# A change to a kernel

A Trainium2 kernel in Tile. Each change is traced through the code before it is run; then its result is given, and at the end why.

## The inputs

From the reference program:

~~~python
D_MODEL = 1024
BATCH = 1
SEQ = 128
DEPTH = 2
DEC_BATCH = 1
DEC_SEQ = 512
PAST_LEN = 128
GRID_W = 64
MIX_W = D_MODEL // 2
N_BRANCH = 4
H_A = 4
DK_A = MIX_W // H_A
DV_A = MIX_W // H_A
W_B = MIX_W
LRU_BLOCKS = 8
LRU_BW = W_B // LRU_BLOCKS
LRU_C = 8.0
H_C = 4
DK_C = MIX_W // H_C
DV_C = MIX_W // H_C
H_D = 4
DK_D = MIX_W // H_D
DV_D = MIX_W // H_D
W_D = MIX_W
CONV_K = 4
CONV_LEFT = 2
CHUNK = 64
CHUNK_D = 16
ROPE_BASE = 10000.0
EPS = 1e-6
IN_SIZES = (MIX_W, MIX_W, MIX_W, MIX_W,
            MIX_W, MIX_W,
            MIX_W, MIX_W, MIX_W, MIX_W, 2 * H_C, 2 * H_C,
            MIX_W, 2 * MIX_W, MIX_W, MIX_W,
            N_BRANCH * D_MODEL)
IN_COLS = sum(IN_SIZES)
kernel_name = 'bidir_hybrid_retention_rglru_gdn_hgrn2_prefix_ctx'
_first_inputs = setup_inputs
_narrow_inputs = setup_inputs
~~~

The reference program's inputs, by name, type and shape:

~~~text
x_prompt: float32 [1, 128, 1024]
x_sample: float32 [1, 512, 1024]
state_ret: float32 [1, 2, 2, 4, 128, 128]
state_lru: float32 [1, 2, 2, 512]
state_gdn: float32 [1, 2, 2, 4, 128, 128]
state_hgrn: float32 [1, 2, 2, 4, 128, 128]
c: float32 [1, 1024]
c_ctx: float32 [1024]
norm_g: float32 [2, 1024]
w_mod: float32 [2, 1024, 3072]
b_mod: float32 [2, 3072]
w_in: float32 [2, 1024, 11792]
ret_decay: float32 [2, 2, 4]
lru_conv_w: float32 [2, 4, 512]
lru_conv_b: float32 [2, 512]
lru_gate_w: float32 [2, 2, 2, 8, 64, 64]
lru_gate_b: float32 [2, 2, 2, 512]
lru_lambda: float32 [2, 2, 512]
gdn_conv_w: float32 [2, 4, 1536]
gdn_a_log: float32 [2, 2, 4]
gdn_dt_bias: float32 [2, 2, 4]
gdn_norm_g: float32 [2, 128]
hgrn_lb: float32 [2, 2, 512]
hgrn_norm_g: float32 [2, 128]
w_branch: float32 [2, 4, 512, 1024]
w_out: float32 [2, 1024, 1024]
final_norm_g: float32 [1024]
~~~

## The kernel

This version passes the check below. Parts that the changes do not touch are left out, as marked.

~~~python
import math
from contextlib import ExitStack
import concourse.bass as bass
import concourse.tile as tile
from concourse import mybir
from concourse._compat import with_exitstack
import concourse._compat as _compat
def _warn_once_fixed(msg, *args, **kwargs):
    kwargs.pop("level", None)
_compat.warn_once_per_call_stack = _warn_once_fixed
_compat.log.warn_once_per_call_stack = _warn_once_fixed
try:
    import concourse.bass as _b
    _b.log.warn_once_per_call_stack = _warn_once_fixed
except Exception:
    pass
F32 = mybir.dt.float32
F32R = mybir.dt.float32r
I32 = mybir.dt.int32
AF = mybir.ActivationFunctionType
OP = mybir.AluOpType
DEPTH = 2
D = 1024
KD = 8
SC, SS = 128, 512
T = SC + SS
NT = T // 128
H = 4
HALVES = ((0, 256), (256, T))
EPS = 1e-6
PADW = 2 + SC + 3 + SS + 1
CONVW = SC + 3 + SS
GRID_W = 64
SEC = {}
# ... lines 35 to 40 left out
COLT = [(n, i) for n in ('aq', 'ak', 'av', 'az', 'bx', 'bz', 'cq', 'ck', 'cv', 'cz',
                         'dq', 'df', 'di', 'dz', 'mg')
        for i in range({'df': 8, 'mg': 32}.get(n, 4))]
CIDX = {c: j for j, c in enumerate(COLT)}
PAR = {}
# ... lines 46 to 52 left out
NPAR = _p + 8
CON = {}
# ... lines 55 to 60 left out
NCON = _c
def conv_off(t):
    return 0 if t == 0 else SC + 3 + 128 * (t - 1)
@with_exitstack
def hybrid_kernel(ctx: ExitStack, tc: tile.TileContext, I, O):
    nc = tc.nc
    V, G, A, PE = nc.vector, nc.gpsimd, nc.scalar, nc.tensor
    cp = ctx.enter_context(tc.tile_pool(name="consts", bufs=1))
    wp = ctx.enter_context(tc.tile_pool(name="weights", bufs=1))
    up = ctx.enter_context(tc.tile_pool(name="work", bufs=1))
    psp = ctx.enter_context(tc.tile_pool(name="psum", bufs=1, space=bass.MemoryType.PSUM))
    dr = ctx.enter_context(tc.tile_pool(name="scratch", bufs=1, space=bass.MemoryType.DRAM))
    NU = 39
    QW, QL, QS = nc.sync, nc.sync, nc.sync
    def U(shape=None, dt=F32, name="u"):
        if shape is None:
            shape = [128, T]
        return up.tile(shape, dt, tag="u", name=name, bufs=NU)
    NPU = 9
    def UP(shape=None, dt=F32, name="p"):
        return up.tile([128, T] if shape is None else shape, dt, tag="pu", name=name, bufs=NPU)
    def M2():
        t = psp.tile([128, 1024], F32, tag="m2", name="m2", bufs=2)
        return t[:, :T]
    def M1():
        return psp.tile([128, 512], F32, tag="m1", name="m1", bufs=2)
    def t3(ap, n=NT):
        return ap.rearrange("p (t c) -> p t c", t=n)
    def ts(t):
        return slice(128 * t, 128 * t + 128)
    cs0 = cp.tile([128, KD, 2], F32, name="cs0")
    nc.sync.dma_start(cs0, I['ccol'])
    par = cp.tile([128, NPAR], F32, name="par")
    nc.sync.dma_start(par, I['params'])
    ident = cp.tile([128, 128], F32, name="ident")
    con = cp.tile([128, NCON], F32, name="con")
    lvm = cp.tile([128, 7, 128], I32, name="lvm")
    def K(name):
        a, w = CON[name]
        return con[:, a:a + w]
    def P(name, l, i=0, n=None):
        a, w = PAR[name]
        if n is None:
            n = w
        return par[:, a + l * w + i:a + l * w + i + n]
    def PB(name):
        a, w = PAR[name]
        return par[:, a:a + DEPTH * w]
    ones = cp.tile([128, 128], F32, name="ones")
    V.memset(ones, 1.0)
    mhalf = cp.tile([128, 1], F32, name="mhalf")
    V.memset(mhalf, -0.5)
    def small(w, name):
        return cp.tile([128, w], F32, name=name)
    scr = [cp.tile([128, 48], F32, name=f"scr{i}") for i in range(4)]
    def atanh2(out, z, w):
        z2, p = scr[2][:, :w], scr[3][:, :w]
        V.tensor_mul(z2, z, z)
        V.tensor_scalar(p, z2, 1.0 / 17, None, op0=OP.mult)
        for k in (15, 13, 11, 9, 7, 5, 3):
            V.scalar_tensor_tensor(p, p, 1.0 / k, z2, op0=OP.add, op1=OP.mult)
        V.scalar_tensor_tensor(p, p, 1.0, z, op0=OP.add, op1=OP.mult)
        V.tensor_scalar(out, p, 2.0, None, op0=OP.mult)
    def softplus(out, x, w):
        a, b = scr[0][:, :w], scr[1][:, :w]
        V.tensor_scalar(a, x, -1.0, None, op0=OP.mult)
        V.tensor_tensor(b, a, x, op=OP.min)
        A.activation(a, b, AF.Exp)
        V.tensor_scalar(b, a, 2.0, None, op0=OP.add)
        V.reciprocal(b, b)
        V.tensor_mul(a, a, b)
        atanh2(b, a, w)
        V.scalar_tensor_tensor(out, x, 0.0, b, op0=OP.max, op1=OP.add)
    lg, cpos, cneg, gbh, ea, ha, hb, hbn, ghg, ghh = (small(w, n) for n, w in (
        ('lg', 16), ('cpos', 16), ('cneg', 16), ('gbh', 32), ('ea', 16), ('ha', 16), ('hb', 16), ('hbn', 16), ('ghg', 2), ('ghh', 2)))
    sLt, sW = cp.tile([128, 1024], F32, name="sLt"), cp.tile([128, 1024], F32, name="sW")
    sX, sT = sW[:, :512], sW[:, 512:]
    def prepare():
# ... lines 139 to 168 left out
        for l in range(DEPTH):
            V.tensor_sub(le[:, 8 * l:8 * l + 8], lbp[l], lm)
        A.activation(le, le, AF.Exp)
        V.tensor_add(lr, le[:, :8], le[:, 8:])
        V.reciprocal(lr, lr)
# ... lines 174 to 184 left out
    x_dr = dr.tile([KD, 128, T], F32, name="x_dr")
    br_dr = [[[dr.tile([128, T], F32, name=f"br{l}{b}{i}") for i in range(4)] for b in range(4)]
             for l in range(DEPTH)]
    gc_dr = [dr.tile([40, 128], F32, name=f"gc{l}") for l in range(DEPTH)]
    wcnt = [0]
    def load_w(src, nk=8, m=128):
        raw = wp.tile([128, 8, 128], F32, tag="wraw", name="wraw", bufs=3)
        hi = wp.tile([128, 8, 128], F32R, tag="whi", name="whi", bufs=2)
        lo = wp.tile([128, 8, 128], F32R, tag="wlo", name="wlo", bufs=2)
        QW.dma_start(raw[:, :nk, :m], src)
        A.activation(hi[:, :nk, :m], raw[:, :nk, :m], AF.Copy)
        G.tensor_sub(lo[:, :nk, :m], raw[:, :nk, :m], hi[:, :nk, :m].bitcast(F32))
        return hi, lo
    def product(hi, lo, rh, rl, evac, nk=8, k0=0, m=128, halves=HALVES):
        for a, b in halves:
            ps = psp.tile([128, 512], F32, tag="pj", name="pj", bufs=2)
            n = 0
            for k in range(nk):
                for w, r in ((hi, rh), (hi, rl), (lo, rh)):
                    PE.matmul(ps[:m, :b - a], w[:, k0 + k, :m], r[k][:, a:b],
                              start=(n == 0), stop=(n == 3 * nk - 1))
                    n += 1
            evac(ps[:m, :b - a], a, b)
    def split(src, hi, lo):
        A.activation(hi, src, AF.Copy)
        G.tensor_sub(lo, src, hi.bitcast(F32))
    def ev_copy(dst, scale=None):
        def f(ps, a, b):
            if scale is None:
                A.activation(dst[:, a:b], ps, AF.Copy)
            else:
                A.activation(dst[:, a:b], ps, AF.Copy, scale=scale)
        return f
    def ev_pad(dst):
        def f(ps, a, b):
            if a == 0:
                G.memset(dst[:, 0:2], 0.0)
                G.memset(dst[:, 2 + SC:5 + SC], 0.0)
                G.memset(dst[:, PADW - 1:PADW], 0.0)
                A.activation(dst[:, 2:2 + SC], ps[:, :SC], AF.Copy)
                A.activation(dst[:, 5 + SC:5 + b], ps[:, SC:], AF.Copy)
            else:
                A.activation(dst[:, 5 + a:5 + b], ps, AF.Copy)
        return f
    def ev_silu2(dst):
        def f(ps, a, b):
            A.activation(dst[:, a:b], ps, AF.Tanh, scale=0.5)
            V.scalar_tensor_tensor(dst[:, a:b], dst[:, a:b], 1.0, ps, op0=OP.add, op1=OP.mult)
        return f
    def ev_tanh(dst):
        def f(ps, a, b):
            A.activation(dst[:, a:b], ps, AF.Tanh, scale=0.5)
        return f
    def transposes(src_of, n=NT):
        ps = M2()
        for t in range(n):
            PE.transpose(ps[:, ts(t)], src_of(t), ident)
        return ps
    def inv_norm(src3, scale, eps, name):
        ss = up.tile([128, NT], F32, tag="ss", name="ss", bufs=6)
        junk = up.tile([128, 128], mybir.dt.bfloat16, tag="junk", name="junk", bufs=2)
        for t in range(NT):
            A.activation(junk, src3[:, t, :], AF.Square, accum_out=ss[:, t:t + 1])
        V.tensor_scalar(ss, ss, scale, eps, op0=OP.mult, op1=OP.add)
        rs = up.tile([128, NT], F32, tag="rs", name=name, bufs=6)
        G.tensor_tensor(rs, ss, mhalf.to_broadcast([128, NT]), op=OP.pow)
        return rs
    def finish(pso, z2, gcol, eps, dst):
        o = U(name="fo")
        A.activation(o, pso, AF.Copy)
        rs = inv_norm(t3(o), 1.0 / 128, eps, "ors")
        dg = U(name="fdg")
        G.tensor_tensor(t3(dg), ident[:, None, :].to_broadcast([128, NT, 128]),
                        rs[:, :, None].to_broadcast([128, NT, 128]), op=OP.mult)
        yield
        ps = M2()
        for t in range(NT):
            PE.matmul(ps[:, ts(t)], o[:, ts(t)], dg[:, ts(t)], start=True, stop=True)
        br = U(name="fbr")
        V.scalar_tensor_tensor(br, ps, gcol, z2, op0=OP.mult, op1=OP.mult)
        nc.sync.dma_start(dst, br)
        yield
    def stream_stat(ss, n):
        st = M1()
        for t in range(n):
            PE.matmul(st[:, t:t + 1], ss[:, ts(t)], ones[:, 0:1], start=True, stop=True)
        v = up.tile([128, NT], F32, tag="ss", name="nv", bufs=6)
        V.tensor_scalar(v[:, :n], st[:, :n], 1.0 / D, EPS, op0=OP.mult, op1=OP.add)
        rs = up.tile([128, NT], F32, tag="rs", name="nrs", bufs=6)
        G.tensor_tensor(rs[:, :n], v[:, :n], mhalf.to_broadcast([128, n]), op=OP.pow)
        dg = U(name="ndg")
        V.tensor_tensor(t3(dg[:, :128 * n], n), ident[:, None, :].to_broadcast([128, n, 128]),
                        rs[:, :n, None].to_broadcast([128, n, 128]), op=OP.mult)
        return dg
    def stream_bc(dg, n):
        ps = M1()
        for t in range(n):
            PE.matmul(ps[:, ts(t)], ones, dg[:, ts(t)], start=True, stop=True)
        return ps[:, :128 * n]
    def sum_sq(x, ss, first):
        n = x.shape[-1]
        if first:
            A.activation(ss[:, :n], x, AF.Square)
        else:
            sq = U(name="sq")
            A.activation(sq[:, :n], x, AF.Square)
            V.tensor_add(ss[:, :n], ss[:, :n], sq[:, :n])
    mod = [cp.tile([128, 24, 2], F32, name=f"mod{l}") for l in range(DEPTH)]
    macc = [cp.tile([128, 24, 4], F32, name=f"macc{l}") for l in range(DEPTH)]
    csil = cp.tile([128, KD, 2], F32, name="csil")
    gsc = [cp.tile([128, KD, 2], F32, name=f"gsc{l}") for l in range(DEPTH)]
    def cond_silu():
        cs = []
        for g in range(2):
            for a in range(2):
                c, t = U([128, 512], name="cbc"), U([128, 512], name="cth")
                nc.sync.dma_start(c, I['cvec'][:, g, 512 * a:512 * a + 512])
                A.activation(t, c, AF.Tanh, scale=0.5)
                V.scalar_tensor_tensor(c, t, 1.0, c, op0=OP.add, op1=OP.mult)
                cs.append(c)
        return cs
    def mod_dots(l, cs, c):
        for a in range(2):
            w = UP([128, 512], name="wm")
            QW.dma_start(w, I['w_mod'][l, c, :, 512 * a:512 * a + 512])
            for g in range(2):
                junk = up.tile([128, 512], mybir.dt.bfloat16, tag="mjunk", name="mjunk", bufs=1)
                V.scalar_tensor_tensor(junk, w, 1.0, cs[2 * g + a], op0=OP.mult, op1=OP.mult,
                                       accum_out=macc[l][:, c, 2 * g + a:2 * g + a + 1])
    def modulation(l, cs, lo, hi):
# ... lines 315 to 323 left out
        if lo <= 8 and hi >= 16:
            V.scalar_tensor_tensor(gsc[l], mod[l][:, 8:16], 1.0,
                                   P('norm_g', l)[:, :, None].to_broadcast([128, KD, 2]),
                                   op0=OP.add, op1=OP.mult)
        if hi == 24:
            V.tensor_scalar(mod[l][:, 16:24], mod[l][:, 16:24], 0.5, None, op0=OP.mult)
    def h_part(l, k, x, rb, a, b, hh, hl):
        hk = U(name="hk")
        V.tensor_tensor(hk[:, a:b], x[:, a:b], rb, op=OP.mult)
        for g, (s0, s1) in enumerate(((0, SC), (SC, T))):
            p, q = max(a, s0), min(b, s1)
            if p < q:
                A.activation(hk[:, p:q], hk[:, p:q], AF.Identity, scale=gsc[l][:, k, g:g + 1],
                             bias=mod[l][:, k, g:g + 1])
        if k % 2:
            V.tensor_copy(hh[:, a:b], hk[:, a:b])
        else:
            A.activation(hh[:, a:b], hk[:, a:b], AF.Copy)
        (G if k % 2 else V).tensor_sub(hl[:, a:b], hk[:, a:b], hh[:, a:b].bitcast(F32))
    def h_tiles():
        return [U(dt=F32R, name="hh") for _ in range(KD)], [U(dt=F32R, name="hl") for _ in range(KD)]
    def first_h():
        A.activation(csil, cs0, AF.Tanh, scale=0.5)
        V.scalar_tensor_tensor(csil, csil, 1.0, cs0, op0=OP.add, op1=OP.mult)
        xs, sst = [], [U(name="ss") for _ in HALVES]
        for k in range(KD):
            xt = U(name="x0")
            nc.sync.dma_start(xt, I['xT'][k])
            for i, (a, b) in enumerate(HALVES):
                sum_sq(xt[:, a:b], sst[i], k == 0)
            xs.append(xt)
            if k == 0:
                nc.sync.dma_start(ident, I['ident'])
                cs = cond_silu()
        dgs = [stream_stat(sst[i], (b - a) // 128) for i, (a, b) in enumerate(HALVES)]
        rbs = [stream_bc(dgs[i], (b - a) // 128) for i, (a, b) in enumerate(HALVES)]
        hh, hl = h_tiles()
        ps = M2()
        acc = macc[0]
        for k in range(KD):
            w = wp.tile([128, KD, 128], F32, tag="wraw", name="wm", bufs=3)
            QW.dma_start(w, I['w_shift'][k])
            for j in range(KD):
                PE.matmul(ps[:, 2 * k:2 * k + 2], w[:, j, :], csil[:, j, :], start=(j == 0), stop=(j == KD - 1))
            V.scalar_tensor_tensor(mod[0][:, k], ps[:, 2 * k:2 * k + 2], 0.5,
                                   P('b_mod', 0, k, 1).to_broadcast([128, 2]), op0=OP.mult, op1=OP.add)
            mod_dots(0, cs, 8 + k)
            av = acc[:, 8 + k].rearrange("p (g a) -> p g a", a=2)
            m = mod[0][:, 8 + k]
            V.tensor_tensor(m, av[:, :, 0], av[:, :, 1], op=OP.add)
            V.scalar_tensor_tensor(m, m, 0.5, P('b_mod', 0, 8 + k, 1).to_broadcast([128, 2]), op0=OP.mult, op1=OP.add)
            V.scalar_tensor_tensor(gsc[0][:, k], m, 1.0, P('norm_g', 0, k, 1).to_broadcast([128, 2]),
                                   op0=OP.add, op1=OP.mult)
            for i, (a, b) in enumerate(HALVES):
                h_part(0, k, xs[k], rbs[i], a, b, hh[k], hl[k])
        return hh, hl
    def layer(l, hh, hl):
        def proj(name, i, evac):
            hi, lo = load_w(I['w_in'][l, CIDX[name, i]])
            product(hi, lo, hh, hl, evac)
        gg = {}
        def gdn_gates():
            hi, lo = load_w(I['w_ab'][l], m=16)
            cab = UP([16, T], name="cab")
            product(hi, lo, hh, hl, ev_copy(cab), m=16)
            ps = M1()
# ... lines 390 to 392 left out
            def sm(name):
                return up.tile([128, NT, 8], F32, tag=name, name=name, bufs=1)
# ... lines 395 to 399 left out
            def fl(x):
                return x.rearrange("p t c -> p (t c)")
# ... lines 402 to 425 left out
        def gc_rows(d, h):
            R = U(name="R")
            src = gc_dr[l]
            nc.sync.dma_start(t3(R), bass.AP(tensor=src.tensor, offset=src.offset + (d * 4 + h) * 128,
                                             ap=[[0, 128], [1024, NT], [1, 128]]))
            return R
        def conv(xp, wcol, dst, bias=None):
            if bias is None:
                V.tensor_scalar(dst[:, :CONVW], xp[:, :CONVW], wcol(0), None, op0=OP.mult)
            else:
                V.tensor_scalar(dst[:, :CONVW], xp[:, :CONVW], wcol(0), bias, op0=OP.mult, op1=OP.add)
            for j in (1, 2, 3):
                V.scalar_tensor_tensor(dst[:, :CONVW], xp[:, j:j + CONVW], wcol(j), dst[:, :CONVW],
                                       op0=OP.mult, op1=OP.add)
        def gdn_in(h, S):
            for j, nm in enumerate(('ck', 'cq', 'cv')):
                xp = UP([128, PADW], name="xp")
                proj(nm, h, ev_pad(xp))
                yield
                S[nm] = xp
        def gdn_conv(h, S, nm):
            cs = U([128, PADW], name="cs")
            widx = {'cq': 0, 'ck': 4, 'cv': 8}[nm] + h
            conv(S.pop(nm), lambda j: P('gconv_w', l, 12 * j + widx, 1), cs)
            th = U([128, PADW], name="cth")
            A.activation(th[:, :CONVW], cs[:, :CONVW], AF.Tanh, scale=0.5)
            V.scalar_tensor_tensor(cs[:, :CONVW], th[:, :CONVW], 1.0, cs[:, :CONVW], op0=OP.add, op1=OP.mult)
            return cs
        def gdn_prep(h, S):
# ... lines 455 to 471 left out
            for d in range(2):
                R = gc_rows(d, h)
# ... lines 474 to 501 left out
        def gdn_solve(h, S):
            l_dr = dr.tile([2, 20, 1024], F32, tag="l_dr", name="l_dr", bufs=2)
# ... lines 504 to 519 left out
            for i in range(31):
                n, m = 31 - i, i // 2 + 1
                tv = sT[:, :m * n].rearrange("p (c r) -> p c r", r=n)
                V.tensor_tensor(tv, X3[:, :m, i:i + 1].to_broadcast([128, m, n]),
                                L3[:, i:i + 1, i + 1:].to_broadcast([128, m, n]), op=OP.mult)
                V.tensor_tensor(X3[:, :m, i + 1:], X3[:, :m, i + 1:], tv, op=OP.subtract)
                if i % 8 == 7:
                    yield
            xr = up.tile([128, 512], F32, tag="sxr", name="sxr", bufs=1)
            A.activation(xr[64:], sX[64:, ::-1], AF.Copy)
            d_dr = dr.tile([2, 20, 1024], F32, tag="d_dr", name="d_dr", bufs=2)
            for d in range(2):
                for q in range(2):
                    src = (sX if d == 0 else xr)[64 * d + 32 * q:64 * d + 32 * q + 20]
                    par_ = q if d == 0 else 1 - q
                    dst = bass.AP(tensor=d_dr.tensor, offset=d_dr.offset + d * 20480 + 32 * par_,
                                  ap=[[1024, 20], [64, 16], [1, 32]])
# ... lines 537 to 539 left out
        def gdn_inv(h, S, d):
            d_dr = S['d_dr']
            ct = up.tile([128, NT, 32], F32, tag="dcmp", name="dct", bufs=4)
            nc.sync.dma_start(ct, bass.AP(tensor=d_dr.tensor, offset=d_dr.offset + d * 20480,
                                          ap=[[32, 128], [4096, NT], [1, 32]]))
            cn = up.tile([128, NT, 32], F32, tag="dcmp", name="dcn", bufs=4)
            V.transpose(cn.rearrange("p t c -> p (t c)"), ct.rearrange("p t c -> p (t c)"))
            full = []
            for cmp_ in (ct, cn):
                f = U(name="dfull")
                G.tensor_tensor(f.rearrange("p (t b c) -> p t b c", t=NT, b=4),
                                cmp_[:, :, None, :].to_broadcast([128, NT, 4, 32]),
                                K('bm')[:, None, :, None].to_broadcast([128, NT, 4, 32]), op=OP.mult)
                full.append(f)
            yield
            Dt, Dn = full
# ... lines 556 to 581 left out
        def gdn_chain(h, S):
            kn, kt, vt = S['kn'], S['kt'], S['vt']
            SH, VN, QE = {}, {}, {}
            for d in range(2):
                SH[d] = U(name="gS")
                VN[d] = U(name="gvn")
                R = gc_rows(d, h)
                A.activation(R, R, AF.Exp)
                QE[d] = U(name="qe")
                G.tensor_tensor(QE[d], S['qn'], R, op=OP.mult)
            nc.sync.dma_start(SH[0][:, ts(1)], I['state_gdn'][l, 0, h])
            nc.sync.dma_start(SH[1][:, ts(4)], I['state_gdn'][l, 1, h])
            yield
            seq = {0: [0, 1, 2, 3, 4], 1: [0, 4, 3, 2, 1]}
            for n in range(5):
                for d in range(2):
                    t = seq[d][n]
                    c = 4 * d + h
                    def col(nm):
                        return gg[nm][:, t, c:c + 1]
                    if t == 0:
                        r = vt[:, ts(0)]
                    else:
                        ps = M1()
                        PE.matmul(ps[:, :128], kn[:, ts(t)], SH[d][:, ts(t)], start=True, stop=True)
                        r = up.tile([128, 128], F32, tag="r", name="r", bufs=3)
# ... lines 608 to 611 left out
                    if n < 4:
                        vk = up.tile([128, 128], F32, tag="vk", name="vk", bufs=3)
                        V.tensor_scalar(vk, ps[:, :128], col('kd'), None, op0=OP.mult)
                        ps = M1()
                        PE.matmul(ps[:, :128], kt[:, ts(t)], vk, start=True, stop=True)
                        if t == 0:
                            sn = up.tile([128, 128], F32, tag="sn", name="sn", bufs=2)
                            A.activation(sn, ps[:, :128], AF.Copy)
                            nc.sync.dma_start(O['new_gdn'][l, d, h], sn)
                        else:
                            t2 = seq[d][n + 1]
                            V.scalar_tensor_tensor(SH[d][:, ts(t2)], SH[d][:, ts(t)], col('etot'), ps[:, :128],
                                                   op0=OP.mult, op1=OP.add)
                yield
            S['z'] = UP(name="gz")
            proj('cz', h, ev_silu2(S['z']))
            yield
            ps = M2()
            for t in range(NT):
                ops = []
                for d in range(2):
                    ops.append((S['attn', d][:, ts(t)], VN[d][:, ts(t)]))
                    if t:
                        ops.append((QE[d][:, ts(t)], SH[d][:, ts(t)]))
                for n, (a, b) in enumerate(ops):
                    PE.matmul(ps[:, ts(t)], a, b, start=(n == 0), stop=(n == len(ops) - 1))
            yield from finish(ps, S['z'], ghg[:, l:l + 1], EPS * 128, br_dr[l][2][h])
        def hgrn_in(h, S):
            q = UP(name="hq")
            proj('dq', h, ev_silu2(q))
            yield
            S['q'] = q
            for d in range(2):
                th = UP(name="hth")
                proj('df', 4 * d + h, ev_tanh(th))
                c = 8 * l + 4 * d + h
                k = U(name="hk%d" % d)
                V.tensor_scalar(k, th, hbn[:, c:c + 1], hb[:, c:c + 1], op0=OP.mult, op1=OP.add)
                V.tensor_scalar(th, th, hb[:, c:c + 1], ha[:, c:c + 1], op0=OP.mult, op1=OP.add)
                V.tensor_scalar(th, th, 1e-30, None, op0=OP.max)
                S['f', d], S['k', d] = th, k
                yield
            v = UP(name="hv")
            proj('di', h, ev_copy(v))
            yield
            S['v'] = v
        def hgrn_mix(h, S):
# ... lines 659 to 661 left out
            cb = up.tile([128, 2, T], F32, tag="hcb", name="hcb", bufs=1)
            V.tensor_tensor(cb[:, 0], q, fb, op=OP.mult)
            V.tensor_tensor(cb[:, 1], q, ff, op=OP.mult)
            C, B_ = cb[:, 0], cb[:, 1]
            ps = transposes(lambda t: S['v'][:, ts(t)])
            vt = U(name="hvt")
            A.activation(vt, ps, AF.Copy)
# ... lines 669 to 676 left out
            for lev in range(7):
                B = 1 << lev
                nb = T // (2 * B)
                def hv(x, half):
                    return x.rearrange("p (b two o) -> p b two o", two=2, o=B)[:, :, half, :]
                def tv(x, half):
                    return x[:, :2 * nb].rearrange("p (b two) -> p b two", two=2)[:, :, half:half + 1] \
                        .to_broadcast([128, nb, B])
# ... lines 685 to 697 left out
                for i, x in enumerate((tf, tb)):
                    n = up.tile([128, T // 2], F32, tag="htot%d" % i, name="htot", bufs=2)
# ... lines 700 to 707 left out
            for d, x in enumerate((kf, kb)):
                ps = transposes(lambda t: x[:, ts(t)])
                kt = U(name="hkt")
                A.activation(kt, ps, AF.Copy)
                yield
                SH[d] = U(name="hS")
                yield from states(d, kt, vt, SH[d], 'hgrn', h, lambda t: tot[d][:, t:t + 1])
            S['z'] = UP(name="hz")
            proj('dz', h, ev_silu2(S['z']))
            yield
# ... lines 718 to 725 left out
        def states(d, kt, vt, SH, nm, h, dec):
            seq = [1, 2, 3, 4] if d == 0 else [4, 3, 2, 1]
            nc.sync.dma_start(SH[:, ts(seq[0])], I['state_' + nm][l, d, h])
            ps = M2()
            for t in [0] + seq[:3]:
                PE.matmul(ps[:, ts(t)], kt[:, ts(t)], vt[:, ts(t)], start=True, stop=True)
            sn = up.tile([128, 128], F32, tag="sn", name="sn", bufs=2)
            A.activation(sn, ps[:, ts(0)], AF.Copy)
            nc.sync.dma_start(O['new_' + nm][l, d, h], sn)
            for n in range(3):
                V.scalar_tensor_tensor(SH[:, ts(seq[n + 1])], SH[:, ts(seq[n])], dec(seq[n]), ps[:, ts(seq[n])],
                                       op0=OP.mult, op1=OP.add)
            yield
        rt = {}
        def ret_tables():
            dm = cp.tile([128, 4, 128], F32, tag="r_dm", name="r_dm")
            qd = cp.tile([128, 2, 4, 128], F32, tag="r_qd", name="r_qd")
            kd = cp.tile([128, 2, 4], F32, tag="r_kd", name="r_kd")
            gt = cp.tile([128, 8], F32, tag="r_gt", name="r_gt")
            lgl = lg[:, 8 * l:8 * l + 8]
            tab = U([128, 512], name="tab")
            nc.sync.dma_start(tab, I['tables'])
            dpos, dneg, iup, idn = (tab[:, 128 * i:128 * i + 128] for i in range(4))
            A.activation(gt, lgl, AF.Exp, scale=128.0)
            tmp = U([128, 128], name="r_tmp")
            for h in range(4):
                V.tensor_scalar(tmp, dneg, lgl[:, 4 + h:5 + h], None, op0=OP.mult)
                V.scalar_tensor_tensor(dm[:, h], dpos, lgl[:, h:h + 1], tmp, op0=OP.mult, op1=OP.add)
                A.activation(dm[:, h], dm[:, h], AF.Exp)
                V.tensor_add(dm[:, h], dm[:, h], ident)
                for d in range(2):
                    c = lgl[:, 4 * d + h:4 * d + h + 1]
                    A.activation(qd[:, d, h], iup if d == 0 else idn, AF.Exp, scale=c)
                    A.activation(kd[:, d, h:h + 1], K('cdn' if d == 0 else 'cup'), AF.Exp, scale=c)
            rt.update(dm=dm, qd=qd, kd=kd, gt=gt)
        def ret_in(h, S):
            for nm, sc_ in (('ak', 128.0 ** -0.5), ('aq', None), ('av', None)):
                x = UP(name="r" + nm)
                proj(nm, h, ev_copy(x, sc_))
                S[nm] = x
# ... lines 766 to 773 left out
        def ret_mix(h, S):
# ... lines 775 to 797 left out
            for d in range(2):
                SH[d] = U(name="rS")
                qs[d] = U(name="rqd")
                (G if d else V).tensor_tensor(t3(qs[d]), t3(q),
                                              rt['qd'][:, d, h][:, None, :].to_broadcast([128, NT, 128]), op=OP.mult)
                yield from states(d, kts[d], vt, SH[d], 'ret', h, lambda t: rt['gt'][:, 4 * d + h:4 * d + h + 1])
            S['z'] = UP(name="rz")
            proj('az', h, ev_silu2(S['z']))
            yield
# ... lines 807 to 812 left out
                    PE.matmul(ps[:, ts(t)], a, b, start=(n == 0), stop=(n == len(ops) - 1))
            yield from finish(ps, S['z'], 0.5, EPS, br_dr[l][0][h])
        lruo = up.tile([128, 2, 4], F32, tag="lruo", name="lruo", bufs=1)
        def lru_in(c, S):
            xp = UP([128, PADW], name="lxp")
            proj('bx', c, ev_pad(xp))
            xb = U([128, PADW], name="lxb")
            conv(xp, lambda j: P('conv_w', l, 4 * j + c, 1), xb, bias=P('conv_b', l, c, 1))
            S['x'] = xb
            yield
        def lru_mix(c, S):
            xb = S['x']
            gw = up.tile([128, 4, 128], F32, tag="lgw", name="lgw", bufs=2)
            nc.sync.dma_start(gw, I['lru_gw'][l, c])
            segs = ((0, SC, 0), (SC, 512, SC + 3), (512, T, 512 + 3))
            hs = []
            for d in range(2):
                gts = []
                for g in range(2):
                    ps = M2()
                    for a, b, o in segs:
                        PE.matmul(ps[:, a:b], gw[:, 2 * d + g, :], xb[:, o:o + b - a], start=True, stop=True)
                    t = U(name="lt")
                    bi = (l * 2 + d) * 8 + g * 4 + c
                    A.activation(t, ps, AF.Tanh, scale=0.5, bias=gbh[:, bi:bi + 1])
                    gts.append(t)
                tr, ti = gts
                ci = (l * 2 + d) * 4 + c
                cn, cpv = cneg[:, ci:ci + 1], cpos[:, ci:ci + 1]
                a = U(name="la")
                A.activation(a, tr, AF.Exp, scale=cn, bias=cn)
                A.activation(tr, tr, AF.Tanh, scale=cpv, bias=cpv)
                a2 = U(name="la2")
                A.activation(a2, a, AF.Square)
                V.scalar_tensor_tensor(tr, a2, 1.0, tr, op0=OP.add, op1=OP.mult)
                V.tensor_scalar(tr, tr, 1e-12, None, op0=OP.max)
                A.activation(tr, tr, AF.Sqrt)
                for x0, x1, o in ((0, SC, 0), (SC, T, SC + 3)):
                    V.scalar_tensor_tensor(ti[:, x0:x1], ti[:, x0:x1], 1.0, xb[:, o:o + x1 - x0],
                                           op0=OP.add, op1=OP.mult)
                V.scalar_tensor_tensor(ti, tr, 0.5, ti, op0=OP.mult, op1=OP.mult)
                hst = U(name="lh")
                for x0, x1, init in ((0, SC, 0.0), (SC, T, P('lru0', l, 4 * d + c, 1))):
                    s = slice(x0, x1) if d == 0 else slice(x1 - 1, x0 - 1 if x0 else None, -1)
                    V.tensor_tensor_scan(hst[:, s], a[:, s], ti[:, s], init, op0=OP.mult, op1=OP.add)
                e = SC - 1 if d == 0 else 0
                G.tensor_copy(lruo[:, d, c:c + 1], hst[:, e:e + 1])
                hs.append(hst)
                yield
            S['z'] = UP(name="lz")
            proj('bz', c, ev_silu2(S['z']))
            yield
            G.tensor_tensor(hs[0], hs[0], hs[1], op=OP.add)
            br = U(name="lbr")
            V.scalar_tensor_tensor(br, hs[0], 0.5, S['z'], op0=OP.mult, op1=OP.mult)
            nc.sync.dma_start(br_dr[l][1][c], br)
            if c == 3:
                nc.sync.dma_start(O['new_lru'][:, l], lruo)
            yield
        ys = [None] * KD
        yh, yl = [None] * KD, [None] * KD
        def merge(order):
            for n, b in enumerate(order):
                bh, bl = [], []
                for i in range(4):
                    raw = U(name="braw")
                    nc.sync.dma_start(raw, br_dr[l][b][i])
                    bh.append(U(dt=F32R, name="bh"))
                    bl.append(U(dt=F32R, name="bl"))
                    split(raw, bh[i], bl[i])
                yield
                for dt in range(KD):
                    tg = UP(name="mg")
                    proj('mg', 8 * b + dt, ev_tanh(tg))
                    if dt % 2 == 0:
                        wb = load_w(I['w_branch'][l, b, dt // 2])
                    if n == 0:
                        ys[dt] = U(name="y")
                    def ev(ps, a, e, dt=dt, n=n, tg=tg):
                        if n == 0:
                            V.scalar_tensor_tensor(ys[dt][:, a:e], tg[:, a:e], 1.0, ps, op0=OP.add, op1=OP.mult)
                        else:
                            V.scalar_tensor_tensor(tg[:, a:e], tg[:, a:e], 1.0, ps, op0=OP.add, op1=OP.mult)
                            (G if n < 3 else V).tensor_tensor(ys[dt][:, a:e], ys[dt][:, a:e], tg[:, a:e], op=OP.add)
                    product(wb[0], wb[1], bh, bl, ev, nk=4, k0=4 * (dt % 2))
                    if n == 3:
                        yh[dt], yl[dt] = U(dt=F32R, name="yh"), UP(dt=F32R, name="yl")
                        split(ys[dt], yh[dt], yl[dt])
                    yield
        def output(after_half):
            xn = [U(name="xn") for _ in range(KD)]
            for n, (a, b) in enumerate(HALVES):
                ss2 = U(name="ss")
                for dt in range(KD):
                    xt = xn[dt]
                    if n == 0:
                        nc.sync.dma_start(xt, I['xT'][dt] if l == 0 else x_dr[dt])
                    hi, lo = load_w(I['w_out'][l, dt])
                    def ev(ps, a, e, dt=dt, xt=xt):
                        for g, (s0, s1) in enumerate(((0, SC), (SC, T))):
                            p, q = max(a, s0), min(e, s1)
                            if p < q:
                                V.scalar_tensor_tensor(xt[:, p:q], ps[:, p - a:q - a], mod[l][:, 16 + dt, g:g + 1],
                                                       xt[:, p:q], op0=OP.mult, op1=OP.add)
                    product(hi, lo, yh, yl, ev, halves=HALVES[n:n + 1])
                    if l + 1 < DEPTH and n:
                        nc.sync.dma_start(x_dr[dt], xt)
                    sum_sq(xt[:, a:b], ss2, dt == 0)
                after_half(n, a, b, xn, ss2)
        return dict(gdn_gates=gdn_gates, gdn_in=gdn_in, gdn_prep=gdn_prep, gdn_solve=gdn_solve, gdn_inv=gdn_inv,
                    gdn_chain=gdn_chain, hgrn_in=hgrn_in, hgrn_mix=hgrn_mix, ret_tables=ret_tables,
                    ret_in=ret_in, ret_mix=ret_mix, lru_in=lru_in, lru_mix=lru_mix, merge=merge, output=output)
    def run_layer(f, l, extra):
        f['gdn_gates']()
        f['ret_tables']()
        st = {k: [{} for _ in range(4)] for k in 'GHRL'}
        ready = set()
        def gdn(h, S):
            yield from f['gdn_prep'](h, S)
            yield from f['gdn_solve'](h, S)
            for d in range(2):
                yield from f['gdn_inv'](h, S, d)
            yield from f['gdn_chain'](h, S)
        mix = {'G': gdn, 'H': f['hgrn_mix'], 'R': f['ret_mix'], 'L': f['lru_mix']}
        inp = {'G': f['gdn_in'], 'H': f['hgrn_in'], 'R': f['ret_in'], 'L': f['lru_in']}
        order = [(c[0], int(c[1])) for c in 'G0 H0 G1 H1 R0 G2 H2 R1 L0 G3 H3 R2 L1 R3 L2 L3'.split()]
        lanes = [[o for o in order if o[0] in ks] for ks in ('G', 'HRL')]
        cur = [None, None]
        def step(lane):
            if cur[lane] is None:
                if not lanes[lane] or lanes[lane][0] not in ready:
                    return False
                k, i = lanes[lane].pop(0)
                cur[lane] = mix[k](i, st[k][i])
            try:
                next(cur[lane])
            except StopIteration:
                cur[lane] = None
            return True
        rate = (4, 3)
        def advance():
            for n in range(max(rate)):
                for lane in range(2):
                    if n < rate[lane]:
                        step(lane)
        for k, i in order:
            for _ in inp[k](i, st[k][i]):
                advance()
            ready.add((k, i))
        while step(1):
            step(0)
        while step(0):
            pass
        for _ in f['merge']((0, 1, 3, 2)):
            if extra:
                next(extra, None)
        for _ in extra or ():
            pass
    def rest(l):
        cs = cond_silu()
        yield from modulation(l, cs, 16, 24)
        if l + 1 < DEPTH:
            yield from modulation(l + 1, cs, 0, 16)
# ... lines 976 to 978 left out
    for l in range(DEPTH):
        f = layer(l, hh, hl)
        run_layer(f, l, rest(l))
        nxt = []
        def after_half(n, a, b, xn, ss):
            rb = stream_bc(stream_stat(ss, (b - a) // 128), (b - a) // 128)
            if l + 1 < DEPTH:
                if n == 0:
                    nxt.extend(h_tiles())
                for k in range(KD):
                    h_part(l + 1, k, xn[k], rb, a, b, nxt[0][k], nxt[1][k])
            else:
                for k in range(KD):
                    V.scalar_tensor_tensor(xn[k][:, a:b], rb, par[:, a0 + k:a0 + k + 1], xn[k][:, a:b],
                                           op0=OP.mult, op1=OP.mult)
                    nc.sync.dma_start(O['y'][k, :, a:b], xn[k][:, a:b])
# ... lines 995 to 1008 left out
    def tiles(w, n):
        return np.ascontiguousarray(w.reshape(w.shape[0], w.shape[1] // 128, 128, n, 128).transpose(0, 3, 2, 1, 4))
# ... lines 1011 to 1020 left out
    gw = np.zeros((DEPTH, 4, 128, 4, 128), f)
# ... lines 1022 to 1029 left out
    def chan(a):
        n = a.shape[-1] // 128
        a = a.reshape(a.shape[:-1] + (n, 128))
        return np.moveaxis(a, -1, 0).reshape(128, -1)
    def bc(a):
        return np.broadcast_to(a.reshape(1, -1), (128, a.size))
# ... lines 1036 to 1069 left out
    tab = np.concatenate([d[n] for n in ('dpos', 'dneg', 'iup', 'idn')], 1).astype(f)
# ... lines 1071 to 1075 left out
_OUTS = {'y': (KD, 128, T), 'new_ret': (DEPTH, 2, H, 128, 128), 'new_lru': (128, DEPTH, 2, 4),
         'new_gdn': (DEPTH, 2, H, 128, 128), 'new_hgrn': (DEPTH, 2, H, 128, 128)}
def _post(r):
    import numpy as np
    y = r['y'].reshape(D, T).T
    lru = r['new_lru'].transpose(1, 2, 3, 0).reshape(1, DEPTH, 2, 512)
    return (np.ascontiguousarray(y[None, :SC]), np.ascontiguousarray(y[None, SC:]), r['new_ret'][None],
            np.ascontiguousarray(lru), r['new_gdn'][None], r['new_hgrn'][None])
def kernel(**inputs):
    import concourse.bacc as _bacc
    from concourse.bass_utils import run_bass_kernel_spmd as _run
    nc = _bacc.Bacc("TRN2", target_bir_lowering=False, num_devices=1)
    arrays = _prep(inputs)
    ins = {k: nc.dram_tensor(f"in_{k}", v.shape, mybir.dt.from_np(v.dtype), kind="ExternalInput").ap()
           for k, v in arrays.items()}
    outs = {k: nc.dram_tensor(f"out_{k}", s, F32, kind="ExternalOutput").ap() for k, s in _OUTS.items()}
    with tile.TileContext(nc) as tc:
        hybrid_kernel(tc, ins, outs)
    r = _run(nc, [{f"in_{k}": v for k, v in arrays.items()}], core_ids=[0])
    return _post({k: r.results[0][f"out_{k}"] for k in _OUTS})
~~~

## The check

Each version is built for the chip and then run in the instruction-level simulator with its race detector on. The run must end, and the outputs must be finite and agree with the reference within bounds. A version can fail by a data race, a semaphore race, a deadlock, NaN or inf, wrong values, a read of memory that it has not written, or a refusal by the build. The simulator fills memory that was never written with NaN and refuses most reads of bytes that still belong to an earlier tile. Tile gives a tile its slot at its first write; tiles of one tag take their slots in the order in which the code first writes them, while other ready work may be reordered; a deadlock over slots is found when the kernel is built.

## Change 1, to the kernel above

~~~diff
--- before.py
+++ after.py
@@ -70,17 +70,20 @@
     up = ctx.enter_context(tc.tile_pool(name="work", bufs=1))
     psp = ctx.enter_context(tc.tile_pool(name="psum", bufs=1, space=bass.MemoryType.PSUM))
     dr = ctx.enter_context(tc.tile_pool(name="scratch", bufs=1, space=bass.MemoryType.DRAM))
-    NU = 39
+    NU_0, NU_A, NU_B = 17, 14, 9
     QW, QL, QS = nc.sync, nc.sync, nc.sync
-    def U(shape=None, dt=F32, name="u"):
-        if shape is None:
-            shape = [128, T]
-        return up.tile(shape, dt, tag="u", name=name, bufs=NU)
-    NPU = 9
+    lane = [0]
+    NUS = (NU_0, NU_A, NU_B)
+    def U(shape=None, dt=F32, name="u", on=None):
+        ln = lane[0] if on is None else on
+        return up.tile([128, T] if shape is None else shape, dt, tag="u%d" % ln, name=name, bufs=NUS[ln])
+    def small_tile(shape, tag, bufs, name=None, dt=F32):
+        return up.tile(shape, dt, tag="%s%d" % (tag, lane[0]), name=name or tag, bufs=bufs)
+    NPU = 11
     def UP(shape=None, dt=F32, name="p"):
         return up.tile([128, T] if shape is None else shape, dt, tag="pu", name=name, bufs=NPU)
     def M2():
-        t = psp.tile([128, 1024], F32, tag="m2", name="m2", bufs=2)
+        t = psp.tile([128, 1024], F32, tag="m2%d" % (lane[0] > 1), name="m2", bufs=1)
         return t[:, :T]
     def M1():
         return psp.tile([128, 512], F32, tag="m1", name="m1", bufs=2)
@@ -188,7 +191,7 @@
     gc_dr = [dr.tile([40, 128], F32, name=f"gc{l}") for l in range(DEPTH)]
     wcnt = [0]
     def load_w(src, nk=8, m=128):
-        raw = wp.tile([128, 8, 128], F32, tag="wraw", name="wraw", bufs=3)
+        raw = wp.tile([128, 8, 128], F32, tag="wraw", name="wraw", bufs=2)
         hi = wp.tile([128, 8, 128], F32R, tag="whi", name="whi", bufs=2)
         lo = wp.tile([128, 8, 128], F32R, tag="wlo", name="wlo", bufs=2)
         QW.dma_start(raw[:, :nk, :m], src)
@@ -241,12 +244,12 @@
             PE.transpose(ps[:, ts(t)], src_of(t), ident)
         return ps
     def inv_norm(src3, scale, eps, name):
-        ss = up.tile([128, NT], F32, tag="ss", name="ss", bufs=6)
-        junk = up.tile([128, 128], mybir.dt.bfloat16, tag="junk", name="junk", bufs=2)
+        ss = small_tile([128, NT], "ss", 3)
+        junk = small_tile([128, 128], "junk", 2, dt=mybir.dt.bfloat16)
         for t in range(NT):
             A.activation(junk, src3[:, t, :], AF.Square, accum_out=ss[:, t:t + 1])
         V.tensor_scalar(ss, ss, scale, eps, op0=OP.mult, op1=OP.add)
-        rs = up.tile([128, NT], F32, tag="rs", name=name, bufs=6)
+        rs = small_tile([128, NT], "rs", 3)
         G.tensor_tensor(rs, ss, mhalf.to_broadcast([128, NT]), op=OP.pow)
         return rs
     def finish(pso, z2, gcol, eps, dst):
@@ -268,11 +271,11 @@
         st = M1()
         for t in range(n):
             PE.matmul(st[:, t:t + 1], ss[:, ts(t)], ones[:, 0:1], start=True, stop=True)
-        v = up.tile([128, NT], F32, tag="ss", name="nv", bufs=6)
+        v = small_tile([128, NT], "ss", 3)
         V.tensor_scalar(v[:, :n], st[:, :n], 1.0 / D, EPS, op0=OP.mult, op1=OP.add)
-        rs = up.tile([128, NT], F32, tag="rs", name="nrs", bufs=6)
+        rs = small_tile([128, NT], "rs", 3)
         G.tensor_tensor(rs[:, :n], v[:, :n], mhalf.to_broadcast([128, n]), op=OP.pow)
-        dg = U(name="ndg")
+        dg = U(name="ndg", on=1)
         V.tensor_tensor(t3(dg[:, :128 * n], n), ident[:, None, :].to_broadcast([128, n, 128]),
                         rs[:, :n, None].to_broadcast([128, n, 128]), op=OP.mult)
         return dg
@@ -286,7 +289,7 @@
         if first:
             A.activation(ss[:, :n], x, AF.Square)
         else:
-            sq = U(name="sq")
+            sq = U(name="sq", on=1)
             A.activation(sq[:, :n], x, AF.Square)
             V.tensor_add(ss[:, :n], ss[:, :n], sq[:, :n])
     mod = [cp.tile([128, 24, 2], F32, name=f"mod{l}") for l in range(DEPTH)]
@@ -297,7 +300,7 @@
         cs = []
         for g in range(2):
             for a in range(2):
-                c, t = U([128, 512], name="cbc"), U([128, 512], name="cth")
+                c, t = U([128, 512], name="cbc", on=1), U([128, 512], name="cth", on=1)
                 nc.sync.dma_start(c, I['cvec'][:, g, 512 * a:512 * a + 512])
                 A.activation(t, c, AF.Tanh, scale=0.5)
                 V.scalar_tensor_tensor(c, t, 1.0, c, op0=OP.add, op1=OP.mult)
@@ -328,7 +331,7 @@
         if hi == 24:
             V.tensor_scalar(mod[l][:, 16:24], mod[l][:, 16:24], 0.5, None, op0=OP.mult)
     def h_part(l, k, x, rb, a, b, hh, hl):
-        hk = U(name="hk")
+        hk = U(name="hk", on=1)
         V.tensor_tensor(hk[:, a:b], x[:, a:b], rb, op=OP.mult)
         for g, (s0, s1) in enumerate(((0, SC), (SC, T))):
             p, q = max(a, s0), min(b, s1)
@@ -345,9 +348,9 @@
     def first_h():
         A.activation(csil, cs0, AF.Tanh, scale=0.5)
         V.scalar_tensor_tensor(csil, csil, 1.0, cs0, op0=OP.add, op1=OP.mult)
-        xs, sst = [], [U(name="ss") for _ in HALVES]
+        xs, sst = [], [U(name="ss", on=1) for _ in HALVES]
         for k in range(KD):
-            xt = U(name="x0")
+            xt = U(name="x0", on=2)
             nc.sync.dma_start(xt, I['xT'][k])
             for i, (a, b) in enumerate(HALVES):
                 sum_sq(xt[:, a:b], sst[i], k == 0)
@@ -361,7 +364,7 @@
         ps = M2()
         acc = macc[0]
         for k in range(KD):
-            w = wp.tile([128, KD, 128], F32, tag="wraw", name="wm", bufs=3)
+            w = wp.tile([128, KD, 128], F32, tag="wraw", name="wm", bufs=2)
             QW.dma_start(w, I['w_shift'][k])
             for j in range(KD):
                 PE.matmul(ps[:, 2 * k:2 * k + 2], w[:, j, :], csil[:, j, :], start=(j == 0), stop=(j == KD - 1))
@@ -525,7 +528,7 @@
                 V.tensor_tensor(X3[:, :m, i + 1:], X3[:, :m, i + 1:], tv, op=OP.subtract)
                 if i % 8 == 7:
                     yield
-            xr = up.tile([128, 512], F32, tag="sxr", name="sxr", bufs=1)
+            xr = sT
             A.activation(xr[64:], sX[64:, ::-1], AF.Copy)
             d_dr = dr.tile([2, 20, 1024], F32, tag="d_dr", name="d_dr", bufs=2)
             for d in range(2):
@@ -585,10 +588,9 @@
             for d in range(2):
                 SH[d] = U(name="gS")
                 VN[d] = U(name="gvn")
-                R = gc_rows(d, h)
-                A.activation(R, R, AF.Exp)
-                QE[d] = U(name="qe")
-                G.tensor_tensor(QE[d], S['qn'], R, op=OP.mult)
+                QE[d] = gc_rows(d, h)
+                A.activation(QE[d], QE[d], AF.Exp)
+                G.tensor_tensor(QE[d], S['qn'], QE[d], op=OP.mult)
             nc.sync.dma_start(SH[0][:, ts(1)], I['state_gdn'][l, 0, h])
             nc.sync.dma_start(SH[1][:, ts(4)], I['state_gdn'][l, 1, h])
             yield
@@ -615,7 +617,7 @@
                         ps = M1()
                         PE.matmul(ps[:, :128], kt[:, ts(t)], vk, start=True, stop=True)
                         if t == 0:
-                            sn = up.tile([128, 128], F32, tag="sn", name="sn", bufs=2)
+                            sn = small_tile([128, 128], "sn", 2)
                             A.activation(sn, ps[:, :128], AF.Copy)
                             nc.sync.dma_start(O['new_gdn'][l, d, h], sn)
                         else:
@@ -645,7 +647,7 @@
                 th = UP(name="hth")
                 proj('df', 4 * d + h, ev_tanh(th))
                 c = 8 * l + 4 * d + h
-                k = U(name="hk%d" % d)
+                k = UP(name="hk%d" % d)
                 V.tensor_scalar(k, th, hbn[:, c:c + 1], hb[:, c:c + 1], op0=OP.mult, op1=OP.add)
                 V.tensor_scalar(th, th, hb[:, c:c + 1], ha[:, c:c + 1], op0=OP.mult, op1=OP.add)
                 V.tensor_scalar(th, th, 1e-30, None, op0=OP.max)
@@ -729,7 +731,7 @@
             ps = M2()
             for t in [0] + seq[:3]:
                 PE.matmul(ps[:, ts(t)], kt[:, ts(t)], vt[:, ts(t)], start=True, stop=True)
-            sn = up.tile([128, 128], F32, tag="sn", name="sn", bufs=2)
+            sn = small_tile([128, 128], "sn", 2)
             A.activation(sn, ps[:, ts(0)], AF.Copy)
             nc.sync.dma_start(O['new_' + nm][l, d, h], sn)
             for n in range(3):
@@ -816,13 +818,12 @@
         def lru_in(c, S):
             xp = UP([128, PADW], name="lxp")
             proj('bx', c, ev_pad(xp))
+            S['x'] = xp
+            yield
+        def lru_mix(c, S):
             xb = U([128, PADW], name="lxb")
-            conv(xp, lambda j: P('conv_w', l, 4 * j + c, 1), xb, bias=P('conv_b', l, c, 1))
-            S['x'] = xb
-            yield
-        def lru_mix(c, S):
-            xb = S['x']
-            gw = up.tile([128, 4, 128], F32, tag="lgw", name="lgw", bufs=2)
+            conv(S['x'], lambda j: P('conv_w', l, 4 * j + c, 1), xb, bias=P('conv_b', l, c, 1))
+            gw = up.tile([128, 4, 128], F32, tag="lgw", name="lgw", bufs=1)
             nc.sync.dma_start(gw, I['lru_gw'][l, c])
             segs = ((0, SC, 0), (SC, 512, SC + 3), (512, T, 512 + 3))
             hs = []
@@ -877,8 +878,8 @@
                 for i in range(4):
                     raw = U(name="braw")
                     nc.sync.dma_start(raw, br_dr[l][b][i])
-                    bh.append(U(dt=F32R, name="bh"))
-                    bl.append(U(dt=F32R, name="bl"))
+                    bh.append(U(dt=F32R, name="bh", on=1))
+                    bl.append(U(dt=F32R, name="bl", on=1))
                     split(raw, bh[i], bl[i])
                 yield
                 for dt in range(KD):
@@ -887,7 +888,7 @@
                     if dt % 2 == 0:
                         wb = load_w(I['w_branch'][l, b, dt // 2])
                     if n == 0:
-                        ys[dt] = U(name="y")
+                        ys[dt] = U(name="y", on=2)
                     def ev(ps, a, e, dt=dt, n=n, tg=tg):
                         if n == 0:
                             V.scalar_tensor_tensor(ys[dt][:, a:e], tg[:, a:e], 1.0, ps, op0=OP.add, op1=OP.mult)
@@ -896,13 +897,13 @@
                             (G if n < 3 else V).tensor_tensor(ys[dt][:, a:e], ys[dt][:, a:e], tg[:, a:e], op=OP.add)
                     product(wb[0], wb[1], bh, bl, ev, nk=4, k0=4 * (dt % 2))
                     if n == 3:
-                        yh[dt], yl[dt] = U(dt=F32R, name="yh"), UP(dt=F32R, name="yl")
+                        yh[dt], yl[dt] = U(dt=F32R, name="yh", on=2), UP(dt=F32R, name="yl")
                         split(ys[dt], yh[dt], yl[dt])
                     yield
         def output(after_half):
-            xn = [U(name="xn") for _ in range(KD)]
+            xn = [U(name="xn", on=1) for _ in range(KD)]
             for n, (a, b) in enumerate(HALVES):
-                ss2 = U(name="ss")
+                ss2 = U(name="ss", on=1)
                 for dt in range(KD):
                     xt = xn[dt]
                     if n == 0:
@@ -938,23 +939,25 @@
         order = [(c[0], int(c[1])) for c in 'G0 H0 G1 H1 R0 G2 H2 R1 L0 G3 H3 R2 L1 R3 L2 L3'.split()]
         lanes = [[o for o in order if o[0] in ks] for ks in ('G', 'HRL')]
         cur = [None, None]
-        def step(lane):
-            if cur[lane] is None:
-                if not lanes[lane] or lanes[lane][0] not in ready:
+        def step(n):
+            if cur[n] is None:
+                if not lanes[n] or lanes[n][0] not in ready:
                     return False
-                k, i = lanes[lane].pop(0)
-                cur[lane] = mix[k](i, st[k][i])
+                k, i = lanes[n].pop(0)
+                cur[n] = mix[k](i, st[k][i])
+            lane[0] = n + 1
             try:
-                next(cur[lane])
+                next(cur[n])
             except StopIteration:
-                cur[lane] = None
+                cur[n] = None
+            lane[0] = 0
             return True
         rate = (4, 3)
         def advance():
             for n in range(max(rate)):
-                for lane in range(2):
-                    if n < rate[lane]:
-                        step(lane)
+                for i in range(2):
+                    if n < rate[i]:
+                        step(i)
         for k, i in order:
             for _ in inp[k](i, st[k][i]):
                 advance()
~~~

### Trace

1. Hunks in order.
 - Pools: tag "u" (39 slots) becomes "u0", "u1", "u2" with 17, 14 and 9. "pu" goes from 9 to 11. "m2" (2 bufs) becomes "m20" and "m21" with one each.
 - "wraw" goes from 3 to 2, in `load_w` and `first_h`.
 - `inv_norm` and `stream_stat`: ss, rs and junk go through `small_tile`, tagged per lane.
 - `on=1`: ndg, sq, cbc, cth, hk, first ss, bh, bl, xn, ss2. `on=2`: x0, y, yh.
 - `gdn_solve`: `xr = sT` replaces tag "sxr".
 - `gdn_chain`: QE is computed in place in the gc_rows tile.
 - sn becomes per lane; the `hgrn_in` k moves to "pu".
 - LRU: the conv moves from `lru_in` to `lru_mix`; lgw goes from 2 to 1.
 - `step` sets `lane[0] = n + 1` and restores 0; the loop variables are renamed.

2. SBUF space. A [128, 646] fp32 tile takes 2584 bytes, padded to 2592. The u tags hold 40 slots against 39, and "pu" gains 2, so about 3 × 2592 = 7776 is added. Slot sn adds 1024 and junk 512. Removed are 4096 (wraw), 2048 (sxr) and 2048 (lgw), together 8192. Net growth is near 1.2 KB, less if no padded tile lands in u0. The full total cannot be formed, since parts are left out, and the growth is small.

3. PSUM. m2 takes [128,1024] fp32 = 4 KiB = 2 banks. m20 + m21 = 4 banks, m1 = 2, pj = 2, total 8 of the 8 banks the Trainium skill's PSUM page gives. `states` and `finish` each hold one m2 tile and evacuate it into SBUF tiles. In `first_h`, `ps = M2()` is held over eight k while the other code in that loop uses no M2. This closes for the printed users; gdn_prep and gdn_inv are partly hidden.

4. Does `xr = sT` overlap its source? `sX = sW[:, :512]` and `sT = sW[:, 512:]` are disjoint columns. `A.activation(xr[64:], sX[64:, ::-1])` writes partitions 64..127, and the d = 1 DMAs read 64..83 and 96..115. The last elimination step's read of sT on VectorE comes earlier in code, and Tile orders a write after it on the tracked tile. Next head's writes to sT are ordered behind the DMAs the same way. Clean.

5. QE in place: the DMA writes R, ScalarE does exp in place, and GpSimd multiplies with the same access pattern for input and output, all in SBUF. Each element is read before its own slot is written. No partial overlap.

6. LRU: `S['x'] = xp` is written by `ev_pad`: columns 0:2, 2:130, 130:133, 133:645, 645:646, so all 646 are covered. `conv` reads up to 3 + 643 = 646. The "x" entry is present before `ready.add`, so the moved conv reads written bytes.

7. Lane bookkeeping: a generator body runs only inside `next`, with lane[0] = 1 or 2, then 0 again on both the normal and the StopIteration path. The input generators, `gdn_gates`, `ret_tables`, `merge` and `output` therefore run with lane[0] = 0. `run_layer` no longer assigns a local called lane, so the closure reads the list.

8. Tag u2, 9 slots, in first_h and merge: 8 x0 tiles fit. In merge 8 ys live, then yh[0] takes the ninth; `split(ys[0], ...)` releases ys[0], so yh[1] gets its slot. Fits through dt = 7.

9. Tag u1, 14 slots, in merge: cs holds 4, bh and bl hold 8, cth takes one at a time: 13. In `first_h`: 2 ss, 4 cbc, cth or sq, later ndg and hk; below 14. In output: 8 xn + ss2 + sq + ndg + hk = 12 at most at once. These fit.

10. Tag u0, 17 slots. `h_tiles` is unchanged: `[U(dt=F32R, name="hh") for _ in range(KD)], [U(dt=F32R, name="hl") ...]`, 8 + 8 = 16 tiles, called in `first_h` and in `after_half`, both at lane 0. All 16 are read by every `proj` through `product(hi, lo, hh, hl, evac)`, up to merge's last `proj('mg', ...)`. One slot is left for everything else at lane 0. Merge's `raw` uses one at a time: 16 + 1 = 17, which fits.

11. What else takes u0? `ret_tables` runs from `run_layer` right after `gdn_gates`, before any mixer, at lane 0. It has `tab = U([128, 512], name="tab")`, filled by DMA: slot 17. Then `tmp = U([128, 128], name="r_tmp")`, with neither `on=` nor another tag. Its first write is `V.tensor_scalar(tmp, dneg, lgl[:, 4 + h:5 + h], ...)` at h = 0. It needs an eighteenth slot.

12. Can a slot come free first? For tab, that first write itself reads `dneg`, a slice of tab, and later reads are `dpos` in the next line and `iup`/`idn` for h = 0..3. So tab cannot be released before tmp is written. At h = 0 tmp waits for a slot; the writes of tmp at h = 1, 2 and 3 reuse the same tmp and never start.

13. Could hh or hl be released by reordering? Their last readers are the mg projections of the fourth branch. Merge evacuates the branch products through `bh`, `bl`, split from `raw = U(name="braw")`, a u0 tile first written after tmp in tag order. Its DMA also reads br_dr, whose retention part is made from rt['dm'], the blocked table. The pj tiles take their slots in the order in which the code first writes them, and those products come first, so later projections cannot run ahead. The wait closes on itself: tmp waits for hh/hl or tab, and these wait for tmp.

14. In the earlier version one tag of 39 held 16 + 2 at this point, so no such wait existed. The call of first_h lies in left-out lines; for layer 1 the tiles come from `nxt.extend(h_tiles())`, printed, with the same count of 16.

15. "pu" with 11: one H head holds q, two th, two k, v = 6, plus up to three xp of G. The lanes drain meanwhile. Possible pressure; hidden mixer lines leave it open, and it comes after step 11 in code.

16. Weighing: the copies, aliases and lane switch hold up. The slot count in `ret_tables` is 18 live tiles on 17 slots, certain on every schedule, and met when slots are assigned. The forecast is a deadlock over slots, found at build time.

Verdict before the run: it deadlocks (chance of passing: 4 in 100).

### Result

The version deadlocked.

~~~text
DeadlockException: Deadlock detected!
Tile r_gt_12155 (needed by I-12158, InstActivation from kernel.py::751) is waiting for a slot of tag 'r_gt' (without tag= or offset=, a tile's tag is its name) of pool 'consts' (bufs=1); all of that tag's slots are held by r_gt_756.
Tile r_kd_12154 (needed by I-12165, InstActivation from kernel.py::761) is waiting for a slot of tag 'r_kd' (without tag= or offset=, a tile's tag is its name) of pool 'consts' (bufs=1); all of that tag's slots are held by r_kd_755.
Tile lgw_7410 (needed by I-7411, InstDMACopy from kernel.py::827) is waiting for a slot of tag 'lgw' (without tag= or offset=, a tile's tag is its name) of pool 'work' (bufs=1); all of that tag's slots are held by lgw_5714.
Tile r_tmp_760 (needed by I-761, InstTensorScalarPtr from kernel.py::754) is waiting for a slot of tag 'u0' of pool 'work' (bufs=17); all of that tag's slots are held by hh_249, hh_250, hh_251, hh_252, hh_253, hh_254, hh_255, hh_256, hl_257, hl_258, hl_259, hl_260, hl_261, hl_262, hl_263, hl_264, tab_757.
Tile m2_3655 (needed by I-3656, InstMatmult from kernel.py::795) is waiting for a slot of tag 'm21' of pool 'psum' (bufs=1); all of that tag's slots are held by m2_3631.
Tile htot_4501 (needed by I-4502, InstTensorTensor from kernel.py::703) is waiting for a slot of tag 'htot0' of pool 'work' (bufs=2); all of that tag's slots are held by htot_4356, htot_4475.
Tile htot_4503 (needed by I-4504, InstTensorTensor from kernel.py::703) is waiting for a slot of tag 'htot1' of pool 'work' (bufs=2); all of that tag's slots are held by htot_4358, htot_4477.
Tile rav_4539 (needed by I-4571, InstActivation from kernel.py::217) is waiting for a slot of tag 'pu' of pool 'work' (bufs=11); all of that tag's slots are held by hk0_3831, hk1_4033, hq_3546, hth_3772, hth_3974, hv_4088, rak_2574, rak_4205, raq_2721, raq_4376, rz_3859.
[cut]
~~~

## Trying a fix

Steps 10 to 12 found this fault: r_tmp_760 is the eighteenth live tile of u0, whose 17 slots hold sixteen hh/hl tiles and tab_757. Only this scratch needs another pool: u1 has room before any mixer starts, and braw still fits beside hh and hl.

~~~diff
--- before.py
+++ after.py
@@ -750,5 +750,5 @@
             dpos, dneg, iup, idn = (tab[:, 128 * i:128 * i + 128] for i in range(4))
             A.activation(gt, lgl, AF.Exp, scale=128.0)
-            tmp = U([128, 128], name="r_tmp")
+            tmp = U([128, 128], name="r_tmp", on=1)
             for h in range(4):
                 V.tensor_scalar(tmp, dneg, lgl[:, 4 + h:5 + h], None, op0=OP.mult)
~~~

With r_tmp in u1, u0 holds sixteen hh/hl tiles and tab, exactly 17. The earlier u1 tiles are released by work that precedes ret_tables in code, so r_tmp can start and tab is then released. No slots or bytes are added. The remaining risk is a second wait in the cut message, above all on the 11 pu slots or on m21 in partly hidden mixers. Chance of passing: 72 in 100.

The patched version passed the check.

The run confirms that moving `tmp` alone removes the wait and that no second wait lay behind it; the patched version was not run on a chip. The patch cures the fault and keeps every part of the change and all slot counts. The cause's "another pool" is inexact: u1 is another tag of pool `work`. By the count, `tab` could move instead of `tmp`.

## Why change 1 failed

A tile waits for a slot of its own tag, so free slots under "u1" and "u2" do not help a tile that falls to lane 0. The rule comes from the message, which names the tag and lists its holders. In the kernel before the change, the same two lines drew on one tag with 39 slots, which left room beside `hh` and `hl`.

On a chip. The build stops while the instructions are being ordered, so no program exists and nothing reaches a chip.

On a chip. The build stops while the instructions are being ordered, so no program exists and nothing reaches a chip.

The trace in hindsight. The forecast was right, and steps 10 to 12 decided it. Step 13 is false where it says "Merge evacuates the branch products through `bh`, `bl`". They are the operands passed to `product`, and `ev` evacuates into `ys[dt]` or `tg`. The cycle still holds, since `raw` comes after `tmp` in the tag's order. Step 15's six H tiles match the message, but the other five holders are `rak` twice, `raq` twice and `rz`, not `xp`. That wait was a consequence: the patched version keeps the 11 "pu" slots and passes. It also keeps "m20", "m21" and every slot count, so it settles what steps 2 and 3 left open in the space total and in the left-out mixer lines.

To carry over. When one shared tile tag is split into per-lane tags, count for each new tag the tiles live together at every call that draws on it, including calls that keep the default lane in setup helpers such as `ret_tables`. Check whether the waiting tile's first write itself reads a tile that holds one of the slots.
